# A change to a kernel

A Trainium2 kernel in raw Bass. Each change is traced through the code before it is run; then its result is given, and at the end why.

## The inputs

From the reference program:

~~~python
D_MODEL = 1024
BATCH = 1
SEQ = 512
DEPTH = 2
N_MIXERS = 2
POOL_WINDOWS = (2, 4, 8, 16)
N_POOL_GROUPS = len(POOL_WINDOWS)
POOL_GROUP_DIM = D_MODEL // N_POOL_GROUPS
HEAD_DIM = 64
N_HEADS = D_MODEL // HEAD_DIM
DIL_CONFIGS = ((128, 1), (512, 4), (2048, 16))
N_DIL_GROUPS = len(DIL_CONFIGS)
ATTN_WIDTH = N_HEADS * HEAD_DIM
QKV_WIDTH = N_DIL_GROUPS * 3 * ATTN_WIDTH
D_FF = 2816
MACARON_WEIGHT = 0.5
ALPHA = (2.0 * DEPTH) ** 0.25
BETA = (8.0 * DEPTH) ** -0.25
LN_EPS = 1e-5
MASK_VALUE = -1e30
N_A = DEPTH // 2
N_B = DEPTH - N_A
N_META = 16
A_EXPAND = 128
A_HEADS = D_MODEL // A_EXPAND
A_DV = D_MODEL // A_HEADS
A_CHUNK = 64
B_HEADS = 16
B_HDIM = D_MODEL // B_HEADS
Q_BLOCK = 128
FG_BIAS_INIT = 2.0
D_FF_2 = ((8 * D_MODEL // 3 + 63) // 64) * 64
CONV_W = 3
EPS = 1e-6
_drawn_inputs = setup_inputs
def setup_inputs(seed=0):
    out = dict(first_inputs(seed))
    for name, value in second_inputs(seed + 1).items():
        if name != "x":
            out[name + "_2"] = value
    return out
def setup_inputs(seed=0):
    import zlib
    import numpy as np
    out = dict(_drawn_inputs(seed))
    spreads = {}
    factors = {}
    for name, (base, spread) in spreads.items():
        noise = np.random.default_rng([zlib.crc32(name.encode()), seed]).standard_normal(out[name].shape)
        drawn = base * np.exp(spread * noise) if base else spread * noise
        out[name] = jnp.asarray(drawn.astype(out[name].dtype))
    for name, factor in factors.items():
        out[name] = (out[name] * factor).astype(out[name].dtype)
    return out
~~~

## The kernel

This version passes the check below. Parts that the changes do not touch are left out, as marked.

~~~python
from contextlib import ExitStack
import numpy as np
import concourse.bass as bass
from concourse import mybir
F32 = mybir.dt.float32
F32R = mybir.dt.float32r
ACT = mybir.ActivationFunctionType
ALU = mybir.AluOpType
AX_X = mybir.AxisListType.X
P = 128
D = 1024
KD = D // P
S = 512
META = 16
T = S + META
# ... lines 16 to 20 left out
RING = 4
# ... lines 22 to 39 left out
FB = 5
# ... lines 41 to 106 left out
def plan():
    stages = []
    at = dict(
# ... lines 110 to 123 left out
        a0=0,
# ... lines 125 to 133 left out
    def add(kind, counts={}, **more):
        lead = stages[-1].get("lead", 0) if stages else 0
        held = [st["halved"] for st in stages if "halved" in st][-1:] or [0]
        stages.append(dict(kind=kind, led=max(0, lead - AHEAD), held=held[0], **at, **more))
        for key, n in counts.items():
            at[key + "0"] += n
# ... lines 140 to 143 left out
        add(kind, dict(u=units, t=KD, z=halved, e=halved * len(chunks), **sums, **more.pop("counts")),
            chunks=chunks, halved=halved, lead=lead, **more)
# ... lines 146 to 170 left out
    outs = ("norm00",)
# ... lines 172 to 234 left out
        for part in range(4):
# ... lines 236 to 238 left out
        both, down = w["ffn_w_up_2"][l], w["ffn_w_down_2"][l]
# ... lines 240 to 257 left out
def build(nc, wstream, xT, metaT, params, consts, out):
    with ExitStack() as ctx:
# ... lines 260 to 273 left out
        res = at("res", [P, KD, T])
# ... lines 275 to 336 left out
        mix = at("mix", [P, KD, T], offset=x_lo_at)
# ... lines 338 to 364 left out
        f_qk = at("f_qk", [P, 2, 2, T])
# ... lines 366 to 384 left out
        ps = ctx.enter_context(nc.psum_tensor("ps", [P, 8, 512], F32))
# ... lines 386 to 392 left out
        s_evac = sem("s_evac")
# ... lines 394 to 425 left out
        s_mx = sem("s_mx")
        s_add = sem("s_add")
# ... lines 428 to 438 left out
        FX = {name: sem("s_f_" + name) for name in (
            "tab", "one", "c", "turnc", "negc", "vtr", "val", "score", "take", "mask", "max", "turn", "top", "wide", "sub", "exp",
            "total", "pv", "log", "rec", "o")}
# ... lines 442 to 444 left out
        def psv(slot, tok=S):
            if two_banks(tok):
                return ps[:, 2 * slot:2 * slot + 2, 0:tok // 2]
            return ps[:, 2 * slot, 0:S]
        def sbv(ap, tok=S):
            if two_banks(tok):
                return ap[:, T - tok:T].rearrange("p (a b) -> p a b", a=2)
            return ap[:, META:T]
# ... lines 453 to 456 left out
        def half_cols(tok, h):
            c0, n = half_of(tok, h)
            return slice(c0, c0 + n)
        def half_bank(slot, tok, h):
            return ps[:, 2 * slot + h, 0:half_of(tok, h)[1]]
        def beside(st, k, tile=None, split=None):
# ... lines 463 to 484 left out
        def added_on_vector(st):
            return range(KD - 2, KD) if st["halved"] == 1 else range(0)
# ... lines 487 to 568 left out
        def _(sp):
# ... lines 570 to 593 left out
            for h in range(2):
                c0, n = half_of(S, h)
                for k in range(0, KD, 2):
                    sp.wait_ge(s_add, STAGES[-1]["a0"] - 2 * KD + KD * h + k + 2)
                    sp.dma_start(out.rearrange("(k p) t -> p k t", p=P)[:, k:k + 2, c0 - META:c0 + n - META],
                                 res[:, k:k + 2, c0:c0 + n]).then_inc(s_out, 16)
            sp.wait_ge(s_out, KD * 16)
        @block.tensor
        def _(pe):
            x_src = (x_hi, x_lo)
            h_src = (h_hi, h_lo)
# ... lines 605 to 610 left out
            def unit(u, slot, tile_slot, tok, src, k0, kn, first=True, last=True, ready=None, between=None):
                pe.wait_ge(s_lo, u + 1)
                for k in range(kn):
                    if ready is not None:
                        pe.wait_ge(ready[0], ready[1] + k)
                    for a, c0, n in halves(tok):
                        m = products(2 * tile_slot + a, slot, k, src, k0 + k, c0, n,
                                     first and k == 0, last and k == kn - 1)
                    if k == kn - 1:
                        m.then_inc(s_unit, 1)
                    if between is not None:
                        between(k)
            late, between = [], []
# ... lines 624 to 680 left out
            def pack(st, i, up):
# ... lines 682 to 685 left out
                done = st["t0"] + 6 + 2 * up
# ... lines 687 to 698 left out
                if first:
                    pe.wait_ge(s_evac, done)
# ... lines 701 to 704 left out
                product(p, 0, 0, x_src, 0, tokens(0), True, True).then_inc(M["prod"], 1)
                if not first:
                    pe.wait_ge(M["add"], 3 * m - 5)
                product(r, 0, 1, x_src, KH, tokens(0), True, True).then_inc(M["prod"], 1)
# ... lines 709 to 724 left out
                product(q, 2, 1, x_src, KH, tokens(1), False, True).then_inc(M["prod"], 1)
# ... lines 726 to 741 left out
            def pack2(st, i):
# ... lines 743 to 760 left out
                product(p, 0, 0, x_src, 0, half_cols(tok, 0), True, True).then_inc(W["prod"], 1)
                past(pe, W["add"], 3 * m)
                product(r, 0, 1, x_src, KH, half_cols(tok, 0), True, True).then_inc(W["prod"], 1)
# ... lines 764 to 775 left out
                product(q, 2, 1, x_src, KH, half_cols(tok, 1), False, True).then_inc(W["prod"], 1)
# ... lines 777 to 885 left out
            def sums_of(st, h):
                full = KD - st["halved"]
                if st["kind"] == "project":
                    if not st["n0"]:
                        pe.wait_ge(s_init, 5 * 16)
                    for q in range(2):
                        pe.wait_ge(s_sum, st["q0"] + 2 * full + 2 * st["halved"] * (h + 1) + q)
                        pe.matmul(ps[:, 2 + h if q else mean_bank(st, h), 0:S // 2], mean_w[:, :],
                                  sums[:, q, half_cols(S, h)], start=True, stop=True).then_inc(s_stat, 1)
# ... lines 895 to 933 left out
            def attend1(st):
# ... lines 935 to 984 left out
                def weigh(p, near):
                    def both(cols, weights, moving, start, stop):
                        for half in range(2):
                            pe.matmul(cols(ps[head(half), 6, :]), weights(half), moving(half),
                                      start=start, stop=stop, skip_group_check=True)
                    if not near:
                        pe.wait_ge(A["val"], 3 * p + 3)
                        pe.wait_ge(A["exp"], 4 * p + 2)
                        for g in (1, 2):
                            for r in range(R4):
                                both(lambda out: out[:, r * P:(r + 1) * P], lambda half: val[:, r, g, head(half)],
                                     lambda half: scored[:, half, g - 1, r * P:(r + 1) * P], (g, r) == (1, 0), False)
                        return
                    pe.wait_ge(A["exp"], 4 * p + 4)
                    for b in range(R4):
                        lo, hi = window(b)
                        both(lambda out: by_query(out)[:, :, lo // R4:hi // R4],
                             lambda half: val[:, b, 0, head(half)],
                             lambda half: by_query(scored[:, half, 2 + b % 2, :])[:, :, lo // R4:hi // R4],
                             False, b == 3)
# ... lines 1005 to 1061 left out
            def hgrn(st):
# ... lines 1063 to 1111 left out
                def step(n, odd, before, before2):
# ... lines 1113 to 1115 left out
                    for j in range(0 if not start else 4, 4):
                        u, t = st["u0"] + 4 * n + j, st["t0"] + 4 * n + j
                        pe.wait_ge(s_evac, t - 1 if not (isinstance(n, int) and n == 1) else t - 3 + j)
                        unit(u, (st["u0"] + j) % RING, j % 2, T, x_src, 0, KD)
# ... lines 1120 to 1151 left out
            def fox_values(st):
# ... lines 1153 to 1161 left out
                def turn_gates():
                    pe.wait_ge(FX["c"], 6)
                    for b in range(FB):
# ... lines 1165 to 1168 left out
                for n in range(3, 1 + KD):
                    u, t = st["u0"] + n, st["t0"] + n
                    pe.wait_ge(s_evac, t - 1)
                    unit(u, u % RING, n % 2, T, x_src, 0, KD)
# ... lines 1173 to 1178 left out
            def fox(st):
                def head(half):
                    return slice(HD * half, HD * half + HD)
                def score(p, c):
# ... lines 1183 to 1186 left out
                    if p >= 1 and c == 1:
                        pe.wait_ge(FX["sub"], 2 * p)
                    at_ = 0
                    for kb, q0, n in FOX_PIECES[c]:
                        keys = fox_keys(kb)
                        for half in range(2):
                            m = pe.matmul(ps[0:keys, 2 + 2 * c + half, at_:at_ + n],
                                          f_qk[head(half), p % 2, 0, P * kb:P * kb + keys],
                                          f_qk[head(half), p % 2, 1, q0:q0 + n], start=True, stop=True)
                        at_ += n
                    m.then_inc(FX["score"], 1)
                def turn(p):
                    for half in range(2):
                        pe.wait_ge(FX["max"], 8 * p + 4 * half + 4)
                        for q in range(FB):
# ... lines 1202 to 1205 left out
                def widen(p, half):
                    pe.wait_ge(FX["top"], 2 * p + 2)
                    if half and p >= 1:
                        pe.wait_ge(FX["o"], 2 * p)
                    for q in range(FB):
                        n = fox_keys(q)
# ... lines 1212 to 1235 stand in the diff
                    for part, lo, hi in ((0, 0, P), (0, P, FOX_SPLIT), (1, FOX_SPLIT, T)):
                        out, at_ = fox_sum(p, part, 1), lo - part * FOX_SPLIT
                        for half in range(2):
                            x = fox_total(half)[:, lo:hi] if lo else fox_x(p, half, 0, lo, hi - lo)
# ... lines 1240 to 1243 left out
                def jobs(p, c):
                    if p >= 0 and c in (1, 2, 3):
                        score(p, c - 1)
                    if p >= 1 and c == 5:
                        weigh(p - 1, 0, (0, 1))
                        weigh(p - 1, 1, (0, 1))
                    if p >= 1 and c == 8:
                        weigh(p - 1, 1, (2, 3, 4))
# ... lines 1252 to 1256 left out
                        widen(p, c // 2 - 7)
                pe.wait_ge(FX["val"], KD)
                pe.wait_ge(FX["negc"], 1)
                pe.wait_ge(s_hlo, st["h0"])
# ... lines 1261 to 1270 stand in the diff
                    jobs(KD - 1, c)
# ... lines 1272 to 1279 stand in the diff
                       fox_values=fox_values, fox=fox)
            for st in STAGES:
                if st["kind"] in run:
                    run[st["kind"]](st)
        @block.scalar
        def _(act):
            def split(u, slot):
# ... lines 1287 to 1291 left out
                act.activation(w_hi[:, slot], raw[:, slot], ACT.Copy).then_inc(s_hi, 1)
# ... lines 1293 to 1301 left out
            def load(st):
                split(0, 0)
                load_silu()
                for h in range(2):
                    for k in range(KD):
                        if k % 2 == 0:
                            act.wait_ge(s_x[h][k // 2], 16)
                        act.activation(x_hi[:, k, half_cols(S, h)], res[:, k, half_cols(S, h)], ACT.Copy)\
# ... lines 1310 to 1314 left out
            def glu(st):
# ... lines 1316 to 1318 left out
                def high(i, up, step):
# ... lines 1320 to 1330 left out
                    elif step == 3:
# ... lines 1332 to 1334 left out
                    if step == 0:
                        act.activation(w_hi[:, slot], raw[:, pack_slot(st, 2 * up)], ACT.Copy).then_inc(M["hi"], 1)
                    elif step == 3:
                        act.activation(w_hi[:, slot, 0:KH], raw[:, pack_slot(st, 2 * up + 1), KH:KD], ACT.Copy)\
                            .then_inc(s_hi, 2)
                    else:
                        x = m_sum[:, 2:4] if step == 1 else m_sum[:, 0:2]
                        act.activation(w_hi[:, slot], x.rearrange("p b k n -> p (b k) n"), ACT.Copy).then_inc(M["hi"], 1)
                def high_plain(step):
# ... lines 1344 to 1346 left out
                    act.activation(w_hi[:, u % RING], raw[:, u % RING], ACT.Copy).then_inc(s_hi, 1)
                def plain_gate(i, f):
# ... lines 1349 to 1351 left out
                    act.activation(pair[:, f, META:T], psv(2 * f), ACT.Silu).then_inc(s_silu, 1)
                def combined(c):
                    act.wait_ge(M["t"], 4 * st["r0"] + (1, 2, 3, 4)[c])
                    act.activation(t_hi[:, c], t_f[:, c], ACT.Copy, scale=-1.0 if c == 1 else 1.0)\
# ... lines 1356 to 1365 left out
                def packs(i, parts=(0, 1)):
                    b = quad_of(st, i)
                    start = isinstance(i, int) and i == 2
                    for up in parts:
# ... lines 1370 to 1375 left out
                        def snap(order, bank, n, half):
                            act.wait_ge(M["prod"], 6 * m + order)
                            act.activation(out(n, half), ps[:, bank, 0:HALF], ACT.Copy).then_inc(M["snap"], 1)
# ... lines 1379 to 1449 left out
            def project(st):
                chunks, full, m = st["chunks"], KD - st["halved"], st["halved"]
                def square(k, h, before):
                    act.wait_ge(s_sum, st["q0"] + 1 + 2 * before)
                    c = slice(META, T) if h is None else half_cols(S, h)
                    act.activation(pair[:, 0, c], res[:, k, c], ACT.Square).then_inc(s_sq, 1)
# ... lines 1456 to 1465 left out
                def affine(h, k):
# ... lines 1467 to 1472 left out
                    else:
                        act.activation(x_hi[:, k, half_cols(S, h)], r, ACT.Identity, bias=bias).then_inc(s_xhi, 1)
# ... lines 1475 to 1577 left out
            def high_mixed(n):
                act.wait_ge(s_win, win_steps(n + 1))
                act.activation(h_hi[:, n, META:T], pair[:, n % 2, META:T], ACT.Copy).then_inc(s_hhi, 1)
            def pool_group(st):
                for v in range(2):
                    split(st["u0"] + v + AHEAD, (st["u0"] + v + AHEAD) % RING)
                    for n in range(4 * v, 4 * v + 4):
# ... lines 1585 to 1592 left out
                        act.activation(h_hi[:, KD + n, META:T], pair[:, n % 2, META:T], ACT.Copy).then_inc(s_hhi, 1)
            def attend1(st):
                def take(p, j):
# ... lines 1596 to 1610 left out
                    act.activation(dst, src, ACT.Copy, scale=scale).then_inc(s_evac, 1)
                def high(p):
                    act.wait_ge(A["att"], p + 1)
                    act.activation(att_hi[:, p, META:T], att[:, p, META:T], ACT.Copy).then_inc(A["hi"], 1)
                def weights(p, near):
                    for half in range(2):
# ... lines 1617 to 1624 left out
                        e.then_inc(A["exp"], 1)
# ... lines 1626 to 1628 left out
                for p in range(KD):
                    for j in range(9):
# ... lines 1631 to 1639 left out
                        take(p, j)
# ... lines 1641 to 1648 left out
            def glu2(st):
# ... lines 1650 to 1656 left out
                def gate_copy(i, f):
# ... lines 1658 to 1660 left out
                    act.activation(sbv(gate_pad(f)[rows, 2:], tok), psv(2 * f, tok)[rows], ACT.Copy).then_inc(s_evac, 1)
                def up_copy(i, f):
# ... lines 1663 to 1665 left out
                    src = psv(2, tok)[P // 2:P] if joint else psv(2 + f if packed else 2 * f + 1, tok)
                    act.activation(sbv(upad2[rows_of(i, f), 1, 2:], tok), src, ACT.Copy).then_inc(s_evac, 1)
                def tap_gate(k, f):
                    past(act, s_h, tile_of(k) - 1)
                    act.activation(pair[:, f, out], shifted(st, gate_pad(f), 2), ACT.Copy, scale=taps_of(st, "g", 2, k))\
# ... lines 1671 to 1674 left out
                def up_tap(i, f):
                    k = 2 * i + f
                    packed = not isinstance(i, int) or FIRST2 <= i <= LAST2
                    act.wait_ge(s_evac, st["t0"] + 4 * i + (3 + f if packed else 2 + 2 * f))
                    act.activation(flat(h_f[:, bass.ds(k, 1), out]), shifted(st, upad2[:, 1, :], 2), ACT.Copy,
                                   scale=taps_of(st, "v", 2, k)).then_inc(W["utap"], 1)
# ... lines 1681 to 1683 left out
                def combined(c):
                    act.wait_ge(W["t"], 4 * st["d0"] + c + 1)
                    act.activation(t2_hi[:, c, :, 0:tok // 2], t2_f[:, c, :, 0:tok // 2], ACT.Copy,
                                   scale=-1.0 if c == 1 else 1.0).then_inc(W["thi"], 1)
                def high(i, step):
# ... lines 1689 to 1696 left out
                    elif step in (0, 3):
# ... lines 1698 to 1700 left out
                    if step == 0:
                        act.activation(w_hi[:, slot], raw[:, slot], ACT.Copy).then_inc(s_hi, 1)
                    elif step == 3:
                        act.activation(w_hi[:, slot, 0:KH], raw[:, pack_slot(st, 1), KH:KD], ACT.Copy).then_inc(s_hi, 1)
                    else:
                        x = m_sum2[:, 2:4] if step == 1 else m_sum2[:, 0:2]
                        act.activation(w_hi[:, slot], x.rearrange("p b k n -> p (b k) n"), ACT.Copy).then_inc(W["hi"], 1)
                def up_high(i, f):
# ... lines 1709 to 1714 left out
                    act.activation(w_hi[:, pack_slot(st, 3 * f)], raw[:, pack_slot(st, 2 + f)], ACT.Copy).then_inc(s_hi, 1)
# ... lines 1716 to 1719 left out
                def snap(i, order, bank, f, h):
# ... lines 1721 to 1723 left out
                        past(act, W["gcv"], 2 * tile_of(2 * i + f) - 2)
                    act.activation(pad_half(st, f, h), ps[:, bank, 0:tok // 2], ACT.Copy).then_inc(W["snap"], 1)
                def pack(i, last=False):
                    p, q, r = pack_banks(0)
# ... lines 1728 to 1735 stand in the diff
                    if not last:
                        high(i + 1, 1)
                    act.wait_ge(W["add"], 3 * m + 3)
                    tap_gate(2 * i, 0)
# ... lines 1740 to 1743 left out
                    act.activation(pad_half(st, 1, 0), ps[:, p, 0:tok // 2], ACT.Copy).then_inc(s_evac, 2)
# ... lines 1745 to 1754 left out
                    up_tap(i, 0)
                def convert(i):
# ... lines 1757 to 1759 left out
                    act.activation(h_hi[:, 2 * i:2 * i + 2, out], h_f[:, 2 * i:2 * i + 2, out], ACT.Copy).then_inc(s_hhi, 2)
# ... lines 1761 to 1765 left out
                up_tap(0, 0)
# ... lines 1767 to 1773 left out
                up_tap(0, 1)
# ... lines 1775 to 1777 left out
                for i in range(1, FIRST2):
                    for f in range(2):
# ... lines 1780 to 1794 left out
                        up_tap(i, f)
# ... lines 1796 to 1801 left out
                up_tap(LAST2, 1)
# ... lines 1803 to 1813 left out
                up_tap(end, 0)
# ... lines 1815 to 1819 left out
                up_tap(end, 1)
# ... lines 1821 to 1824 left out
            def project2(st):
                chunks, full, m = st["chunks"], KD - st["halved"], st["halved"]
                tok = st["tok"]
                def take(k, h, before):
                    act.wait_ge(s_sum2, st["j0"] + 1 + before)
                    if h is None:
                        src = psv(k % RING, tok)
                        dst, sq = sbv(mix[:, k, :], tok), sbv(pair[:, 0, :], tok)
                    else:
                        src, c = half_bank(k % RING, tok, h), half_cols(tok, h)
                        dst, sq = mix[:, k, c], pair[:, 0, c]
                    act.activation(sq, src, ACT.Square).then_inc(s_mixed, 1)
                    act.activation(dst, src, ACT.Copy).then_inc(s_za if h == 0 else s_evac, 1)
                def late_tile(q):
                    act.wait_ge(s_unit, st["u0"] + len(chunks) * (full + q + 1))
                    take(full + q, 1, full + m + q)
                if st["early"] != 1:
                    load_log_exp()
                for k in range(full):
# ... lines 1844 to 1846 left out
                    take(k, None, k)
                for u in own_units(st):
                    split(u, u % RING)
                for q in range(m):
                    act.wait_ge(s_ua, st["e0"] + len(chunks) * (q + 1))
                    take(full + q, 0, full + q)
# ... lines 1853 to 1901 left out
            def roots(tok, *which):
# ... lines 1903 to 1906 left out
                for h, _, _, _, s_step, done in which:
                    r = rstd[:, half_cols(tok, h)]
                    act.wait_ge(s_step, done + 1)
                    act.activation(r, r, ACT.Exp, scale=-0.5).then_inc(s_step, 1)
            def square(st, h, k):
                if h == 0 and k in added_on_vector(st):
                    act.wait_ge(s_addv, k - added_on_vector(st)[0] + 1)
                else:
                    act.wait_ge(s_add, st["a0"] + KD * h + k + 1)
# ... lines 1916 to 1923 left out
            def high(st, h, k):
                act.wait_ge(s_y, st["y0"] + KD * h + k + 1)
                c = half_cols(st["tok"], h)
                act.activation(x_hi[:, k, c], input_of(st)[:, k, c], ACT.Copy).then_inc(s_xhi, 1)
# ... lines 1928 to 1945 left out
            def hgrn(st):
# ... lines 1947 to 1955 left out
                def take(n, odd, j):
# ... lines 1957 to 1959 left out
                    p = psv(j if isinstance(n, int) and n == 0 else j % 2, T)
# ... lines 1961 to 1973 left out
                def copies(n):
                    act.wait_ge(G["turn"], n + 1)
                    act.activation(g_kt[:, :, :], ps[:, 4, :].rearrange("p (b n) -> p b n", n=P), ACT.Copy)\
                        .then_inc(G["kt"], 1)
                    past(act, G["o"], n)
                    act.activation(g_vt[:, :, :], ps[:, 5, :].rearrange("p (b n) -> p b n", n=P), ACT.Copy)\
# ... lines 1980 to 1989 left out
                def high(n):
                    act.wait_ge(G["og"], 2 * n + 2)
                    act.activation(h_hi[:, bass.ds(n, 1), :].rearrange("p a t -> p (a t)"), g_o[:, :], ACT.Copy)\
                        .then_inc(s_hhi, 1)
                def step(n, odd, before, before2):
# ... lines 1995 to 1997 left out
                    take(n, odd, 0)
# ... lines 1999 to 2001 left out
                    take(n, odd, 1)
                    if before:
                        copies(n - 1)
                    take(n, odd, 2)
                    take(n, odd, 3)
# ... lines 2007 to 2026 left out
            def fox_values(st):
                z = f_z[:, :, :]
                for n in range(1 + KD):
# ... lines 2030 to 2032 left out
                    src = psv(2 if n == 2 else n % 2, T)
                    if n == 0:
                        act.activation(sbv(z[:, 0, :], T), src, ACT.Identity,
# ... lines 2036 to 2039 left out
                    act.activation(h_hi[:, v, :], h_mix[:, v, :], ACT.Copy).then_inc(s_hhi, 1)
                    if v >= 2:
                        act.wait_ge(FX["vtr"], v - 1)
                    act.activation(sbv(pair[:, v % 2, :], T), src, ACT.Copy).then_inc(s_evac, 1)
# ... lines 2044 to 2049 left out
            def fox(st):
                def take(p, c):
# ... lines 2052 to 2054 left out
                    for half in range(2):
                        at_ = 0
                        for kb, q0, n in FOX_PIECES[c]:
                            keys = fox_keys(kb)
                            m = act.activation(fox_x(p, half, kb, q0, n), ps[0:keys, 2 + 2 * c + half, at_:at_ + n],
                                               ACT.Identity, bias=f_negc[0:keys, kb, 2 * p + half:2 * p + half + 1])
                            at_ += n
                        m.then_inc(FX["take"], 1)
                def exponentials(p, half):
                    act.wait_ge(FX["sub"], 2 * p + half + 1)
                    last = NEAR_AT[4]
                    for x in (f_far[p % 2][:, half, :], f_near[p % 2][:, half, 0:last],
                              f_near[p % 2][0:META, half, last:last + META]):
                        m = act.activation(x, x, ACT.Exp)
                    m.then_inc(FX["exp"], 1)
                def unit_out(p, j):
                    w = 2 * p + j
# ... lines 2072 to 2078 stand in the diff
                act.wait_ge(FX["negc"], 1)
                for p in range(KD):
                    if p >= 2:
                        exponentials(p - 2, 0)
                    ahead(2 * p)
                    if p >= 1:
                        take(p - 1, 0)
                    if p >= 2:
                        exponentials(p - 2, 1)
                    if p >= 1:
                        take(p - 1, 1)
                        take(p - 1, 2)
# ... lines 2091 to 2096 left out
                take(KD - 1, 0)
                exponentials(KD - 2, 1)
                take(KD - 1, 1)
                take(KD - 1, 2)
                def high(k):
                    act.wait_ge(FX["o"], 2 * (k + 1))
                    act.activation(h_hi[:, k, :], f_o[:, k, :], ACT.Copy).then_inc(s_hhi, 1)
# ... lines 2104 to 2128 left out
        def _(dve):
# ... lines 2130 to 2142 left out
            def load(st):
                dve.memset(eps[:, 0:1], EPS).then_inc(s_eps, 1)
                split(0, 0)
                for h in range(2):
                    for k in range(KD):
                        dve.wait_ge(s_xhi, KD * h + k + 1)
                        c = half_cols(S, h)
                        dve.tensor_tensor(x_lo[:, k, c], res[:, k, c], x_hi[:, k, c].bitcast(F32), ALU.subtract)\
# ... lines 2151 to 2155 left out
            def glu(st):
                last = KF // 2 - 1
                blocks = raw[:, :, :, :].rearrange("p s (b k) n -> p (s b) (k n)", b=2)
                made = m_sum[:, :, :, :].rearrange("p b k n -> p b (k n)")
                def combine(c):
                    t, b = 4 * st["r0"], before(st)
                    x = [res[:, k0:k0 + KH, tokens(h)] for k0 in (0, KH) for h in range(2)]
# ... lines 2163 to 2168 left out
                    elif c == 1:
# ... lines 2170 to 2187 left out
                def sums_13(i, up):
# ... lines 2189 to 2194 left out
                    dve.tensor_tensor(made[:, 0:4:3], blocks[:, 2 * s:2 * s + 4:3],
                                      blocks[:, 2 * s + 2:2 * s + 3].to_broadcast([P, 2, KH * P]), ALU.add)\
                        .then_inc(M["sum"], 1)
                def sum_2(i, up):
                    i, up = after(i, up)
                    m = pack_of(st, i, up)
                    dve.wait_ge(M["sum"], 3 * m + 1)
                    dve.tensor_tensor(made[:, 2], made[:, 3], blocks[:, 2 * pack_slot(st, 2 * up)], ALU.add)\
                        .then_inc(M["sum"], 1)
# ... lines 2204 to 2262 left out
                def add(i, up, order, snap, bank, n, half):
                    m = pack_of(st, i, up)
                    x = tile(i, n, tokens(half)) if up else pair[:, n, tokens(half)]
                    dve.wait_ge(M["prod"], 6 * m + order)
                    dve.wait_ge(M["snap"], 3 * m + snap)
                    dve.tensor_tensor(x, ps[:, bank, 0:HALF], x, ALU.add).then_inc(M["add"], 1)
# ... lines 2269 to 2351 left out
            def project(st):
# ... lines 2353 to 2360 left out
                def take(k, h, before, taken, count):
# ... lines 2362 to 2393 left out
                def normalise(h, k):
                    n, c = 2 * KD * st["n0"] + KD * h + k + 1, half_cols(S, h)
                    if k == 0:
                        dve.wait_ge(s_var, 10 * st["n0"] + 5 * h + 5)
                    dve.wait_ge(s_cen, n)
                    dve.scalar_tensor_tensor(out=res[:, k, c], in0=res[:, k, c], scalar=par_of(gain, k),
                                             in1=rstd[:, c], op0=ALU.mult, op1=ALU.mult).then_inc(s_nrm, 1)
# ... lines 2401 to 2485 left out
            def pool_in(st):
                def mixed(n):
# ... lines 2488 to 2491 left out
                    u, done = upad[:, n % 2, :], 3 * n
                    if n >= 2:
                        dve.wait_ge(s_win, done - 3)
# ... lines 2495 to 2505 left out
                    dve.wait_ge(s_win, done + 1)
                    dve.tensor_tensor(ends, ends, edge[:, g, :, :], ALU.mult).then_inc(s_win, 1)
                    dve.wait_ge(s_win, done + 2)
# ... lines 2509 to 2529 left out
            def attend1(st):
# ... lines 2531 to 2539 left out
                def add(p, plane):
                    dve.wait_ge(A["score"], 4 * p + plane + 1)
                    if plane == 0 and p >= 1:
                        dve.wait_ge(A["pv"], p)
                    for half in range(2):
                        x, b, y = scored[:, half, plane, :], bias[:, plane, :], ps[:, score_bank(plane, half), :]
                        if plane >= 2:
                            x, b, y = (by_query(ap)[:, :, near_cols(plane)] for ap in (x, b, y))
                        dve.scalar_tensor_tensor(out=x, in0=b, scalar=slope(p, half), in1=y, op0=ALU.mult, op1=ALU.add)\
                            .then_inc(A["add"], 1)
# ... lines 2550 to 2583 left out
                def total(p, plane):
                    for half in range(2):
                        both, x = over_keys[:, half, :], scored[:, half, plane, :]
                        dve.wait_ge(A["exp"], 4 * p + 2 * (plane > 1) + half + 1)
# ... lines 2588 to 2593 left out
                def normalise(p):
                    dve.wait_ge(A["pv"], p + 1)
                    dve.reciprocal(recip[:, :], ps[:, 7, :]).then_inc(A["rec"], 1)
                    dve.wait_ge(A["rec"], p + 1)
                    dve.tensor_tensor(att[:, p, META:T].rearrange("p (i r) -> p r i", r=R4),
                                      ps[:, 6, :].rearrange("p (r i) -> p r i", r=R4),
                                      recip[:, :].rearrange("p (r i) -> p r i", r=R4), ALU.mult).then_inc(A["att"], 1)
# ... lines 2601 to 2644 left out
            def glu2(st):
                tok, out, end = st["tok"], out_cols(st), LAST2 + 1
                blocks = raw[:, :, :, :].rearrange("p s (b k) n -> p (s b) (k n)", b=2)
# ... lines 2648 to 2654 left out
                def combine(c):
                    b = before(st)
                    x = [y_f[:, k0:k0 + KH, half_cols(tok, h)] for k0 in (0, KH) for h in range(2)]
# ... lines 2658 to 2661 left out
                    elif c == 1:
# ... lines 2663 to 2699 left out
                def sums_13(i):
# ... lines 2701 to 2704 left out
                    dve.tensor_tensor(made[:, 0:4:3], blocks[:, 2 * s:2 * s + 4:3],
                                      blocks[:, 2 * s + 2:2 * s + 3].to_broadcast([P, 2, KH * P]), ALU.add)\
                        .then_inc(W["sum"], 1)
                def sum_2(i):
                    dve.wait_ge(W["sum"], 3 * pack2_of(st, i) + 1)
                    dve.tensor_tensor(made[:, 2], made[:, 3], blocks[:, 2 * pack_slot(st, 0)], ALU.add)\
                        .then_inc(W["sum"], 1)
                def sum_4(i):
                    dve.wait_ge(W["sum"], 3 * pack2_of(st, i) + 2)
                    dve.tensor_tensor(made[:, 1], made[:, 2], blocks[:, 2 * pack_slot(st, 0) + 1], ALU.add)\
                        .then_inc(W["sum"], 1)
                def low(i, step):
# ... lines 2717 to 2720 left out
                    elif step in (0, 3):
# ... lines 2722 to 2728 left out
                    elif step == 3:
# ... lines 2730 to 2750 left out
                def add(i, order, snap, bank, f, h):
                    m, x = pack2_of(st, i), pad_half(st, f, h)
                    dve.wait_ge(W["prod"], 6 * m + order)
                    dve.wait_ge(W["snap"], 3 * m + snap)
                    dve.tensor_tensor(x, ps[:, bank, 0:tok // 2], x, ALU.add).then_inc(W["add"], 1)
                def pack(i, last=False):
                    p, q, r = pack_banks(0)
                    low(i, 3)
                    up_conv(i - 1, 1)
                    product(i - 1, 1)
                    add(i, 2, 1, r, 0, 0)
# ... lines 2762 to 2770 stand in the diff
                        low(i + 1, 1)
                    gate_conv(i, 0)
                    up_low(i, 1)
                    gate_conv(i, 1)
# ... lines 2775 to 2802 left out
                for i in range(1, FIRST2):
                    for f in range(2):
                        if i == FIRST2 - 1 and f == 1:
                            sums_13(FIRST2)
                            sum_2(FIRST2)
# ... lines 2808 to 2843 left out
            def project2(st):
# ... lines 2845 to 2847 left out
                def add_square(h, before):
                    c = slice(T - tok, T) if h is None else half_cols(tok, h)
# ... lines 2850 to 2854 left out
                def normalise(h, k):
                    c = half_cols(tok, h)
                    if k == 0:
                        dve.wait_ge(s_root1, 4 * st["v0"] + 2 * h + 2)
                    dve.scalar_tensor_tensor(out=mix[:, k, c], in0=mix[:, k, c], scalar=par_of(st["after"], k),
                                             in1=rstd[:, c], op0=ALU.mult, op1=ALU.mult).then_inc(s_mx, 1)
                for k in range(full):
                    for c in range(len(chunks)):
                        split_ahead(st, k, len(chunks), c, ahead_of(st))
                    add_square(None, k)
                for u in own_units(st):
# ... lines 2866 to 2888 stand in the diff
                            normalise(1, k)
                        if k:
                            add(1, k - 1, s_add)
                for k in range(KD):
                    normalise(0, k)
                    if m > 1 and k == 3:
                        late_tile(0)
                if m == 1:
                    for k in added_on_vector(st):
# ... lines 2898 to 2919 left out
            def inputs(st, h, with_lows=False):
                name, c = st["outs"][0], half_cols(st["tok"], h)
                dve.wait_ge(s_root2, 4 * st["i0"] + 2 * h + 2)
                for k in range(KD):
                    dve.scalar_tensor_tensor(out=input_of(st)[:, k, c], in0=res[:, k, c], scalar=par_of(name, k),
# ... lines 2925 to 2929 left out
            def lows(st, h, ks):
                c = half_cols(st["tok"], h)
# ... lines 2932 to 2944 left out
            def hgrn(st):
# ... lines 2946 to 2994 left out
                def take(n):
# ... lines 2996 to 3114 left out
            def fox(st):
                def mask(p, c):
                    for half in range(2):
                        dve.wait_ge(FX["take"], 6 * p + 2 * c + half + 1)
# ... lines 3119 to 3123 left out
                        else:
                            for kb in ((0,), (1, 4))[c]:
                                n = fox_keys(kb)
                                x = fox_x(p, half, kb, P * kb, n)
                                m = dve.tensor_tensor(x, x, f_mask[0:n, 0:n], ALU.add)
                        m.then_inc(FX["mask"], 1)
                def over_blocks(p, half):
                    for kb in range(1, FB):
                        done, keys, n = 8 * p + 4 * half + kb - 1, fox_keys(kb), T - P * kb
                        m = f_max[0:keys, half, P * kb:T]
                        other = fox_x(p, half, 0, P, n)[0:keys] if kb == 1 else m
                        if kb == 1:
# ... lines 3136 to 3138 left out
                        else:
                            dve.wait_ge(FX["max"], done)
                        dve.tensor_tensor(m, fox_x(p, half, kb, P * kb, n), other, ALU.max).then_inc(FX["max"], 1)
                def total(p):
                    for kb in range(1, FB):
                        keys, n = fox_keys(kb), T - P * kb
                        for half in range(2):
                            both = fox_total(half)[0:keys, P * kb:T]
                            if kb == 1:
                                dve.wait_ge(FX["exp"], 2 * p + half + 1)
                                other = fox_x(p, half, 0, P, n)
                            else:
                                dve.wait_ge(FX["total"], 8 * p + 2 * kb - 3 + half)
                                other = both
                            dve.tensor_tensor(both, fox_x(p, half, kb, P * kb, n), other, ALU.add)\
# ... lines 3154 to 3161 left out
                def shift(p, half):
                    dve.wait_ge(FX["wide"], 2 * p + half + 1)
                    for kb in range(FB):
                        n = T - P * kb
                        x = fox_x(p, half, kb, P * kb, n)
                        m = dve.tensor_tensor(x, x, fox_maxima(p, half)[0:fox_keys(kb), P * kb:T], ALU.subtract)
                    m.then_inc(FX["sub"], 1)
                def normalise(p, part):
                    lo, hi = ((0, FOX_SPLIT), (FOX_SPLIT, T))[part]
                    n = hi - lo
                    dve.wait_ge(FX["pv"], 2 * p + part + 1)
                    dve.wait_ge(FX["o"], 2 * p + part)
                    if p < KD - 2:
                        r = f_recip[:, 0:n]
                        dve.reciprocal(r, fox_sum(p, part, 1)).then_inc(FX["rec"], 1)
                    else:
                        r = f_recips[:, 2 * (p - KD + 2) + part, 0:n]
                    dve.wait_ge(FX["rec"], 2 * p + part + 1)
                    dve.tensor_tensor(f_o[:, p, lo:hi], fox_sum(p, part, 0), r, ALU.mult).then_inc(FX["o"], 1)
                def ahead(w):
                    split(st["u0"] + w + AHEAD, (st["u0"] + w + AHEAD) % RING)
                def job(p):
# ... lines 3184 to 3190 left out
                    if p >= 1:
                        normalise(p - 1, 0)
                        normalise(p - 1, 1)
# ... lines 3194 to 3196 left out
                def last_job():
# ... lines 3198 to 3201 left out
                    normalise(KD - 2, 0)
                    tops(KD - 1)
                    normalise(KD - 2, 1)
# ... lines 3205 to 3208 left out
                    normalise(KD - 1, 0)
                    normalise(KD - 1, 1)
# ... lines 3211 to 3229 left out
        def _(pool):
            def scale_residual(st):
# ... lines 3232 to 3235 left out
                if b["kind"] == "load":
                    for k in range(KD):
                        pool.wait_ge(s_xlo, KD + k + 1)
                        pool.tensor_scalar(res[:, k, META:T], res[:, k, META:T], ALPHA, None, ALU.mult)\
                            .then_inc(s_res, 1)
                    return
                pool.wait_ge(s_xlo, b["x0"] + 2 * KD)
                for h in range(2):
                    c = half_cols(S, h)
# ... lines 3245 to 3257 stand in the diff
                if st["kind"] == "project2":
                    add_mixed(st)
                if st["kind"] == "pool_in":
                    pool.memset(upad[:, :, :], 0.0).then_inc(s_pad, 1)
                    pool.dma_start(edge[:, :, :, :], consts[:, C_POOL:C_POOL + 4 * 2 * EDGE]
# ... lines 3263 to 3320 left out
~~~

## The check

Each version is built for the chip and then run in the instruction-level simulator with its race detector on. The run must end, and the outputs must be finite and agree with the reference within bounds. A version can fail by a data race, a semaphore race, a deadlock, NaN or inf, wrong values, a read of memory that it has not written, or a refusal by the build. The simulator fills memory that was never written with NaN and refuses most reads of bytes that still belong to an earlier tile.

## Change 1, to the kernel above

~~~diff
--- before.py
+++ after.py
@@ -1212,24 +1212,26 @@
                         m = pe.transpose(fox_maxima(p, half)[:, P * q:P * q + n],
                                          f_top[0:n, half, q:q + 1].to_broadcast([n, P]), ident[0:n, 0:n])
                     m.then_inc(FX["wide"], 1)
-                def weigh(p, part, blocks):
+                def weigh(p, part, blocks, heads=(0, 1)):
                     if part == 0:
-                        pe.wait_ge(FX["exp"], 2 * p + 2)
+                        pe.wait_ge(FX["exp"], 2 * p + heads[-1] + 1)
                         if p + 1 < KD:
-                            pe.wait_ge(FX["take"], 6 * p + 9)
+                            pe.wait_ge(FX["take"], 6 * p + 8)
+                    elif p == KD - 2:
+                        pe.wait_ge(FX["take"], 6 * p + 9)
                     lo, hi = ((0, FOX_SPLIT), (FOX_SPLIT, T))[part]
                     for kb in blocks:
                         keys, q0 = fox_keys(kb), max(lo, P * kb)
                         for ones in range(1 if p < KD - 2 else 2):
                             out = fox_sum(p, part, ones)
-                            for half in range(2):
+                            for half in heads:
                                 w = f_ones[0:keys, :] if ones else \
                                     (f_val[:, kb, :] if kb < 4 else f_vlast)[:, P * p + HD * half:P * p + HD * half + HD]
                                 m = pe.matmul(out[head(half), q0 - lo:hi - lo], w,
                                               fox_x(p, half, kb, q0, hi - q0),
                                               start=kb == 0 and not (ones and part == 0),
                                               stop=kb == (1, 4)[part], skip_group_check=True)
-                    if kb == (1, 4)[part] and p >= KD - 2:
+                    if kb == (1, 4)[part] and p >= KD - 2 and heads[-1]:
                         m.then_inc(FX["pv"], 1)
                 def sum_weights(p):
                     pe.wait_ge(FX["total"], 8 * p + 8)
@@ -1261,10 +1263,10 @@
                 for p in range(KD):
                     for j in range(2):
                         u, t = st["u0"] + 2 * p + j, st["t0"] + 2 * p + j
-                        pe.wait_ge(s_evac, t)
+                        pe.wait_ge(s_evac, t - (2 * p + j in (1, 2)))
                         def between(k):
                             jobs(p - 1, KD * j + k + 1)
-                        unit(u, u % RING, 0, T, (x_src, h_src)[j], 0, KD, between=between)
+                        unit(u, u % RING, 1 if (p, j) == (0, 1) else 0, T, (x_src, h_src)[j], 0, KD, between=between)
                 nxt = follower(st)
                 pe.wait_ge(s_evac, nxt["t0"])
                 for c in range(1, 17):
@@ -1272,8 +1274,9 @@
                     if c == 9:
                         begin_high(nxt, 0, range(0, 4))
                 begin_high(nxt, 0, range(4, KD - 1))
-                weigh(KD - 1, 0, (0, 1))
-                weigh(KD - 1, 1, range(FB))
+                for half in range(2):
+                    weigh(KD - 1, 0, (0, 1), (half,))
+                    weigh(KD - 1, 1, range(FB), (half,))
                 begin_low(nxt, 0, range(KD - 1))
             run = dict(glu=glu, project=project, pool_in=pool_in, pool_group=pool_group,
                        attend1=attend1, glu2=glu_conv, project2=project, renorm=renorm, hgrn=hgrn,
@@ -1728,8 +1731,8 @@
                     m = pack2_of(st, i)
                     high(i, 3)
                     up_copy(i - 1, 1)
+                    up_tap(i - 1, 1)
                     snap(i, 1, p, 0, 0)
-                    up_tap(i - 1, 1)
                     up_high(i, 0)
                     snap(i, 3, p, 0, 1)
                     snap(i, 4, q, 1, 1)
@@ -2072,7 +2075,7 @@
                     act.wait_ge(s_unit, st["u0"] + w + 1)
                     if p >= 2:
                         act.wait_ge(FX["score"], 3 * (p - 1))
-                    act.activation(sbv(f_qk[:, p % 2, j, :], T), psv(0, T), ACT.Copy,
+                    act.activation(sbv(f_qk[:, p % 2, j, :], T), psv(1 if w == 1 else 0, T), ACT.Copy,
                                    scale=HD ** -0.5 if j else 1.0).then_inc(s_evac, 1)
                 def ahead(w):
                     split(st["u0"] + w + AHEAD, (st["u0"] + w + AHEAD) % RING)
@@ -2762,9 +2765,9 @@
                     up_low(i, 0)
                     if not last:
                         sums_13(i + 1)
-                        sum_2(i + 1)
                     add(i, 5, 3, p, 1, 1)
                     if not last:
+                        sum_2(i + 1)
                         sum_4(i + 1)
                     add(i, 6, 2, q, 0, 1)
                     if not last:
@@ -2866,23 +2869,27 @@
                     split(u, u % RING)
                 for q in range(m):
                     add_square(0, full + q)
+                def add(h, k, done):
+                    c = half_cols(tok, h)
+                    dve.wait_ge(s_mx, st["a0"] + KD * h + k + 1)
+                    dve.tensor_tensor(res[:, k, c], res[:, k, c], mix[:, k, c], ALU.add).then_inc(done, 1)
                 if not st["outs"]:
                     beside(st, -1, late_tile)
                     for k in range(KD):
                         normalise(0, k)
                         beside(st, k - 1, split=split)
                         beside(st, k, late_tile)
-                    for k in range(KD):
-                        normalise(1, k)
+                    dve.wait_ge(s_add, st["a0"] + KD)
+                    for k in range(KD + 1):
+                        if k < KD:
+                            normalise(1, k)
+                        if k:
+                            add(1, k - 1, s_add)
                     return
                 nxt = st["u0"] + len(chunks) * KD
                 def lead(j):
                     if j < st["lead"]:
                         split(nxt + j, (nxt + j) % RING)
-                def add(h, k, done):
-                    c = half_cols(tok, h)
-                    dve.wait_ge(s_mx, st["a0"] + KD * h + k + 1)
-                    dve.tensor_tensor(res[:, k, c], res[:, k, c], mix[:, k, c], ALU.add).then_inc(done, 1)
                 def second_half():
                     for k in range(KD + 1):
                         if k < KD:
@@ -3245,13 +3252,12 @@
                     for k in range(KD):
                         pool.tensor_scalar(res[:, k, c], res[:, k, c], ALPHA, None, ALU.mult).then_inc(s_scale, 1)
             def add_mixed(st):
-                for h in range(1 if st["outs"] else 2):
-                    c = half_cols(st["tok"], h)
-                    mine = [k for k in range(KD) if not st["outs"] or k not in added_on_vector(st)]
-                    for k in mine:
-                        pool.wait_ge(s_mx, st["a0"] + KD * h + k + 1)
-                        pool.tensor_tensor(res[:, k, c], res[:, k, c], mix[:, k, c], ALU.add)\
-                            .then_inc(s_add, 1 + (KD - len(mine) if k == mine[-1] else 0))
+                c = half_cols(st["tok"], 0)
+                mine = [k for k in range(KD) if not st["outs"] or k not in added_on_vector(st)]
+                for k in mine:
+                    pool.wait_ge(s_mx, st["a0"] + k + 1)
+                    pool.tensor_tensor(res[:, k, c], res[:, k, c], mix[:, k, c], ALU.add)\
+                        .then_inc(s_add, 1 + (KD - len(mine) if k == mine[-1] else 0))
             for n, st in enumerate(STAGES):
                 if st["kind"] == "project":
                     pool.wait_ge(s_stat, 4 * st["n0"] + 4)
~~~

### Trace

1. The diff in order.
 - `weigh` gains `heads`. Its `exp` target follows the head, its `take` wait drops from 6p+9 to 6p+8, and part 1 of p == KD-2 gets the 6p+9 wait. `pv` is raised only when head 1 is included.
 - Tensor `fox`: the `s_evac` wait is one lower for w = 2p+j in (1, 2), and w = 1 goes to tile slot 1 (PSUM banks 2, 3).
 - The last pair's `weigh` runs head by head.
 - Scalar `glu2`: `up_tap(i - 1, 1)` moves before `snap(i, 1, ...)`.
 - Scalar `fox`: w = 1 is read from `psv(1, T)`.
 - Vector `glu2`: `sum_2(i + 1)` moves after `add(i, 5, ...)`.
 - Vector `project2`: the stage without `outs` adds half 1 itself.
 - GpSimd `add_mixed`: only half 0 remains.

2. Waits of `weigh`. `exponentials(p, half)` brings `exp` to 2p+half+1. Heads (0, 1) give 2p+2 as before; (0,) gives 2p+1 and (1,) gives 2p+2. Each `fox_x(p, half, ...)` read therefore follows its own exponentials. The part 1 calls have no `exp` wait, but each stands behind the part 0 call for the same heads on the same engine.

3. The `take` target. Scores of chunk c sit in bank 2+2c+half. For pair p+1, 6p+8 covers chunk 0 on both halves (banks 2, 3), and 6p+9 adds bank 4. Is a later bank written too early? Part 0 ones use `start=kb == 0 and not (ones and part == 0)`, which fits ones sharing the value bank. Part 1 ones are written in `weigh` only for p >= KD-2, and p == KD-2 keeps 6p+9 there. For p < KD-2 they come from `sum_weights`, after `total` 8p+8. The printed Vector lines do not place `total(p)` against `mask(p + 1, 1)`, and the definition of `fox_sum` is left out. No printed line shows a conflict.

4. Last pair by head, counts. Head 0, parts 0 and 1, raise no `pv`. Head 1, part 0 ends at kb = 1 and raises 2p+1; part 1 ends at kb = 4 and raises 2p+2. `normalise(KD-1, part)` waits for those values, and head 0 finished earlier, since matmuls complete in program order. Accumulation bits: `start` at kb = 0 clears only written quadrants. Head 0 covers partitions 0-63, head 1 covers 64-127. By the Trainium skill's PSUM page, the zero region is the bank times the written quadrants, so head 1's clear leaves head 0's sums intact.

5. Last pair, old PSUM contents. Does head 0 write over maxima that `shift(KD-1, 1)` still reads? The `exp` target 2p+1 implies `shift(p, 0)` only. `widen(p, 1)` waits for `FX["o"]` 2p, so the preceding pair's sums were read, and every take of KD-1 preceded its maxima. Both `fox_sum(p, ...)` and `fox_maxima(p, half)` take p, and their bank choice for KD-1 is in left-out lines. This remains an open risk, not a found fault.

6. First units of `fox`. w = 0 waits t0 and fills banks 0, 1. w = 1 also waits t0 and fills banks 2, 3. All earlier evacuations are in t0, and `FX["val"]` and `FX["negc"]` are waited for before the loop. w = 2 waits t0+1, so w = 0 has been read out of banks 0, 1. w = 3 waits t0+3, so w = 2 has been read. From then on it is the old rule. The Scalar source `psv(1 if w == 1 else 0, T)` matches, and `s_unit` u0+w+1 guards it.

7. The removed ordering at w = 2. Inside that unit, after k = 0, `jobs(0, 1)` calls `score(0, 0)`, which writes banks 2, 3 and reads both planes of `f_qk`. That needs `s_evac` t0+2, which the unit wait used to supply. A wait in `score` itself would close it; the four lines at its head, before `if p >= 1 and c == 1`, are left out. What they hold cannot be told. For p >= 1 the unit wait still gives t0+2p+2.

8. Scalar `up_tap` move. For packed i-1 it waits t0+4(i-1)+4 = t0+4i, which `up_copy(i - 1, 1)` just before it raises. The orders within `utap` and within `snap` are each unchanged. The snap now comes slightly later, and the tap waits on nothing beyond this engine's own evacuation, so no cycle forms.

9. Vector `sum_2` move. `W["sum"]` still runs sums_13, sum_2, sum_4; each waits for the previous value. `high(i + 1, 1)` on Scalar may now wait behind `add(i, 5, 3, ...)`. That add needs snap 3m+3, whose three snaps all precede `high(i + 1, 1)`, and product 6m+5. Scalar's work after it already waits `W["add"]` 3m+3, so the printed lines show no cycle.

10. Final `project2`. GpSimd adds half 0 for k = 0..7, raising `s_add` from a0 to a0+8; `mine` has all KD, so the last increment is 1. Vector raises `s_mx` by 8 for half 0 first, so GpSimd can finish while Vector waits at `s_add` a0+KD. Vector then interleaves `normalise(1, k)` with `add(1, k - 1, s_add)`, each add waiting `s_mx` a0+8+k. The `s_add` values a0+9 to a0+16 come only after that wait, so two incrementers never mix. The store waits see the same values.

11. Could Vector's half 1 add beat GpSimd's ALPHA scaling of the same columns? The scaling precedes half 0's adds in the GpSimd stream. Each Q7 core takes its share of instructions in order on its own partitions, and completion needs all cores, so `s_add` a0+KD covers the scaling. Moving `add` above the branch changes no other caller; stages with `outs` keep the same `mine` and half 0.

12. Weighing. No fault is proved. The riskiest new access is `score(0, 0)` into banks 2, 3 and on `f_qk`, whose guard would have to lie in the left-out head of `score`. Next is head 0's early `weigh`, resting on bank choices out of sight. If either is unguarded, the failure is a data race. The visible counts, slots, heads and hand-offs agree, so the forecast is a pass with moderate confidence.

Verdict before the run: it passes the check (chance of passing: 68 in 100).

### Result

The version failed with a data race.

~~~text
PsumBankConflict: PSUM bank conflict (core 0): PE WRITE(ps) and the earlier DVE READ(ps) both use PSUM bank 4, partitions 0-31, and nothing orders them: the earlier instruction is DVE instruction #3016 and engine PE is only synchronized with DVE instructions through #3012.
Prior Instruction I-29683 : DVE TensorTensor out=[dt.float32@f_near1_129_set+1232:[[1664, 128], [1, 144]]] in=[dt.float32@f_near1_129_set+1232:[[1664, 128], [1, 144]], dt.float32@ps_set+2432:[[4096, 128], [1, 144]]] op=AluOpType.subtract 
Current Instruction I-16132 :  PE Matmult out=[dt.float32@ps_set+2048:[[4096, 64], [1, 272]]] in=[dt.float32@f_far1_119_set+256:[[1056, 128], [1, 272]], dt.float32@f_ones_123_set:[[64, 128], [1, 64]]] start_tensor_calc=True stop_tensor_calc=False tile_size=(128, 64) tile_position=(0, 0) 
~~~

## Trying a fix

Step 5 left this overlap open. PE's write at `ps` offset 2048 starts bank 4: 64 partitions, 272 columns, `f_ones`, half 0 of `f_far1`. That is `weigh(KD - 1, 1, range(FB), (0,))` at kb = 0. DVE #3016 reads offset 2432, 144 columns: `shift(KD - 1, 1)` at kb = 3, from column 384 of maxima that start bank 4 and run into bank 5. The new `exp` target 2p+1 covers only `shift(p, 0)`; the old 2p+2 covered both. PE must see `sub` 2p+2 before part 1. Part 0 is likely clear: `shift` at kb = 0 reads banks 4 and 5, and no earlier PE write was reported against it. A wait there keeps head 0's part 0 early. KD-2 is weighed with both heads, so it lacks this slip.

~~~diff
--- before.py
+++ after.py
@@ -1220,4 +1220,7 @@
                     elif p == KD - 2:
                         pe.wait_ge(FX["take"], 6 * p + 9)
+                    else:
+                        if p == KD - 1:
+                            pe.wait_ge(FX["sub"], 2 * p + 2)
                     lo, hi = ((0, FOX_SPLIT), (FOX_SPLIT, T))[part]
                     for kb in blocks:
~~~

`shift(KD - 1, 1)` raises `sub` to 2p+2 after its last read, so the bank 4 write follows it. That shift needs only `wide`, which PE raised earlier, so no cycle should form, and no later `sub` increment exists. Part 0 still runs early; its banks are inferred. The changed `glu2` and final `project2` may not have run before the failure and could hide a second fault. A pass is the likelier outcome. Chance of passing: 80 in 100.

The patched version passed the check.

The run confirms that with the `sub` wait before the last pair's part 1 the check passes; the patched version was not run on a chip. This cures the fault. It gives up the overlap of head 0's part 1 with `shift(KD - 1, 1)`; in head 1's call the wait is redundant. That part 0's banks are clear was inferred, `fox_sum` being left out; the pass agrees. The passing run reported no second fault.

## Why change 1 failed

A TensorE write and a VectorE read in one PSUM bank and quadrant must be ordered, even on different columns. The rule comes from the message and the Trainium skill's PSUM page, which reports a hardware error and wrong data on trn2 when such accesses coincide, so results on a chip could be wrong. Before the change, `exp` 2p+2 ordered the reported write after the reported read through the `sub` wait in `exponentials(p, 1)`.

The trace in hindsight. Step 5 asked the right question and rightly found that 2p+1 implies `shift(p, 0)` only. It then left the point as an open risk, and step 12 ranked `score(0, 0)` above it and forecast a pass. The patched version keeps that access unchanged and passes.

Step 5 also took `pe.wait_ge(FX["o"], 2 * p)` under `if half and p >= 1:` as reassurance. That wait is evidence: `widen(p, 1)` must hold until the preceding pair's sums are read, so half 1's maxima likely reuse sum banks. Space points the same way: maxima of 528 columns need two banks per half, part 1's two sums of 272 columns need two more, part 0's one, and the units hold banks 0 and 1. Nine exceeds eight.

Step 2 checked the lowered `exp` target only against `fox_x` reads, not against the PSUM reads the old 2p+2 had also ordered.

To carry over. When a wait is lowered so that some work may start earlier, follow the old value back through the producer's own waits. List every access that the old value ordered and the new one does not. Check the accesses that may now come early against that list: by bytes in SBUF, and by bank and 32-partition quadrant in PSUM.
